# A change to a kernel

A Trainium2 kernel in Tile. Each change is traced through the code before it is run; then its result is given, and at the end why.

## The inputs

From the reference program:

~~~python
D_MODEL = 1024
BATCH = 1
SEQ = 512
DEPTH = 2
GRID_W = 64
CTX_LEN = 256
N_EVEN = (DEPTH + 1) // 2
N_ODD = DEPTH // 2
MLA_HEADS = 8
MLA_Q_RANK = 384
MLA_KV_RANK = 256
MLA_NOPE = 64
MLA_ROPE = 32
MLA_V = 64
MLA_QK = MLA_NOPE + MLA_ROPE
GQA_HEADS = 8
GQA_KV_HEADS = 2
GQA_DIM = 64
EVEN_SPLITS = (MLA_Q_RANK, MLA_KV_RANK, MLA_ROPE, GQA_HEADS * GQA_DIM,
               GQA_KV_HEADS * GQA_DIM, GQA_KV_HEADS * GQA_DIM)
EVEN_IN = sum(EVEN_SPLITS)
EVEN_MIX = MLA_HEADS * MLA_V + GQA_HEADS * GQA_DIM
MLSTM_HEADS = 8
MLSTM_QK = 64
MLSTM_V = 128
MLSTM_CONV = 3
MLSTM_CHUNK = 64
ODD_SPLITS = (2 * MLSTM_HEADS * MLSTM_QK, MLSTM_HEADS * MLSTM_V, MLSTM_HEADS * MLSTM_V, 4 * MLSTM_HEADS)
ODD_IN = sum(ODD_SPLITS)
D_FF = 2816
FFN_CONV = 3
Q_BLOCK = 128
ROPE_THETA = 10000.0
EPS = 1e-6
CHUNK = 64
N_A_LAYERS = DEPTH // 2
N_B_LAYERS = DEPTH - N_A_LAYERS
D_RNN = D_MODEL
N_LRU_BLOCKS = 8
LRU_BLOCK = D_RNN // N_LRU_BLOCKS
CONV_WIDTH = 4
LRU_C = 8.0
N_HEADS = 8
def setup_inputs(seed=0):
    out = dict(first_inputs(seed))
    for name, value in second_inputs(seed + 1).items():
        if name != "x":
            out[name + "_2"] = value
    return out
def setup_inputs(seed=0):
    import zlib
    import numpy as np
    out = dict(_drawn_inputs(seed))
    spreads = {}
    factors = {'norm1_g': 3.262,
     'ffn_conv_b': 7.068,
     'mla_qa_g': 8.0,
     'mla_kva_g': 7.062,
     'mla_q_g': 8.0,
     'mla_k_g': 8.0,
     'gqa_q_g': 8.0,
     'gqa_k_g': 8.0,
     'ml_conv_b': 7.579,
     'ml_out_g': 2.991,
     'ffn1_norm_2': 4.966,
     'ffn2_norm_2': 5.804,
     'mix_norm_2': 3.497,
     'rec_b_a_2': 8.0,
     'rec_b_x_2': 8.0,
     'kv_norm_2': 4.44,
     'k_norm_2': 8.0,
     'q_norm_2': 8.0,
     'lambda_q1_2': 6.787,
     'lambda_q2_2': 12.041,
     'sub_norm_2': 131.707}
    for name, (base, spread) in spreads.items():
        noise = np.random.default_rng([zlib.crc32(name.encode()), seed]).standard_normal(out[name].shape)
        drawn = base * np.exp(spread * noise) if base else spread * noise
        out[name] = __import__('jax').numpy.asarray(drawn.astype(out[name].dtype))
    for name, factor in factors.items():
        out[name] = (out[name] * factor).astype(out[name].dtype)
    return out
~~~

## The kernel

This version passes the check below. Parts that the changes do not touch are left out, as marked.

~~~python
import math
from contextlib import ExitStack
import numpy as np
import concourse.bacc as _bacc
import concourse.bass as bass
import concourse.tile as tile
from concourse import mybir
from concourse.bass_utils import run_bass_kernel_spmd
from concourse.masks import make_identity
F32 = mybir.dt.float32
F32R = mybir.dt.float32r
AF = mybir.ActivationFunctionType
# ... lines 13 to 16 left out
P = 128
D = 1024
NK = 8
T = 512
TC = 256
TT = T + TC
DFF = 2816
NFF = 22
EPS = 1e-6
NF = DFF // P
GROUPS = ((0, 6), (6, 6), (12, 5), (17, 5))
# ... lines 28 to 36 left out
def colblock(w, c0, n=P):
    return w[:, c0:c0 + n].rearrange("(k p) n -> p k n", p=P)
class Stream:
    def __init__(self, nc, pool, nst, nhl):
        self.nc, self.pool, self.nst, self.nhl = nc, pool, nst, nhl
        self.req, self.i, self.nd, self.ns = [], 0, 0, 0
        self.st, self.hl = {}, {}
    def add(self, key, ap, raw=False):
        self.req.append((key, ap, raw))
# ... lines 46 to 48 left out
        t = self.pool.tile([P, 1024], F32, tag="ws", bufs=self.nst, name=f"ws{j}")
# ... lines 50 to 58 left out
        h = self.pool.tile([P, 1024], F32R, tag="wh", bufs=self.nhl, name=f"wh{j}")
        l = self.pool.tile([P, 1024], F32R, tag="wl", bufs=self.nhl, name=f"wl{j}")
        self.nc.scalar.activation(h[:, :n], t[:, :n], AF.Copy)
        self.nc.vector.tensor_tensor(l[:, :n], t[:, :n], h[:, :n], ALU.subtract)
        self.hl[j] = tuple(z[:, :n].rearrange("p (a b) -> p a b", b=b) for z in (h, l))
# ... lines 64 to 80 left out
    def get(self, key, held=0):
        i = self.i
        assert self.req[i][0] == key, (self.req[i][0], key)
        self.i += 1
        self.advance(i, held)
        return self.hl.pop(i)
class Kernel:
    def __init__(self, tc, I, es):
        self.tc, self.nc, self.I, self.es = tc, tc.nc, I, es
        nc = self.nc
        self.cp = es.enter_context(tc.tile_pool(name="cp", bufs=1))
        self.wp = es.enter_context(tc.tile_pool(name="wp", bufs=1))
# ... lines 93 to 99 left out
        self.ws = Stream(nc, self.wp, 3, 4)
        self.ada_plan, self.ada_run = [], []
    def nm(self, s="t"):
        self.uid += 1
        return f"{s}_{self.uid}"
    def pool(self, name, side=None):
        s = ExitStack()
        p = s.enter_context(self.tc.tile_pool(name=name, bufs=1, side=side))
        return s, p
    def psum(self, **bufs):
        if self.psx is not None:
            self.psx.close()
        self.psx = ExitStack()
        self.ps = self.psx.enter_context(self.tc.tile_pool(name=self.nm("ps"), bufs=1, space=PSUM))
        self.pbufs = bufs or dict(E=1, M=2)
    def bank(self, tag):
        p, n = (self.ps2, 2) if tag == "D" else (self.ps, self.pbufs[tag])
        return p.tile([P, 2, 512] if tag in "DET" else [P, 512], F32, tag=tag, bufs=n, name=self.nm(tag))
    def dbl(self):
        self.nd += 1
        return self.bank("E" if "E" in self.pbufs and self.nd % 3 == 0 else "D")
    def mps(self):
        return self.bank("M")
    def tmp(self, n, dt=F32, tag=None, bufs=2):
        return self.tp.tile([P, n], dt, tag=tag or f"t{n}", bufs=bufs, name=self.nm("t"))
    def consts(self):
# ... lines 126 to 128 left out
        self.ones = cp.tile([P, P], F32, name="ones")
# ... lines 130 to 132 left out
    def vectors(self):
# ... lines 134 to 139 left out
        for name, n in VECS:
# ... lines 141 to 146 left out
            done = 0
# ... lines 148 to 171 left out
    def v(self, name, i, n=1):
        o = self.vo[name] + i
        return self.VC[:, o:o + n]
    def mm3(self, out, w, k, x, sl, start, stop, nk):
        nc = self.nc
        wh, wl = w
        xh, xl = x
# ... lines 179 to 181 left out
    def split(self, hi, lo, src, eng="v", scale=None):
        nc = self.nc
        if scale is None:
            nc.scalar.activation(hi, src, AF.Copy)
            (nc.vector if eng == "v" else nc.gpsimd).tensor_tensor(lo, src, hi, ALU.subtract)
        else:
            nc.scalar.activation(hi, src, AF.Copy, scale=scale)
            nc.vector.scalar_tensor_tensor(lo, src, scale, hi.bitcast(F32), ALU.mult, ALU.subtract)
    def fm(self, outs, w, x, nk=NK, k0=0, kw=0, first=True, last=True):
        nc = self.nc
        wh, wl = w
        xh, xl = x
        for k in range(nk):
            a = first and k == 0
            z = last and k == nk - 1
            for o, s in outs:
                nc.tensor.matmul(o, wh[:, kw + k], xh[:, k0 + k, s], start=a, stop=False)
            for o, s in outs:
# ... lines 200 to 209 stand in the diff
            nc.scalar.activation(acc, x, AF.Square)
            return
        t = self.tmp(T, tag="sq")
# ... lines 213 to 221 stand in the diff
        m = self.tmp(8, tag="rc")
        nc.vector.tensor_scalar(m[:, :nt], q[:, :2 * nt].rearrange("p (t u) -> p t u", u=2)[:, :, 0],
                                1.0 / dim, eps, ALU.mult, ALU.add)
        r = self.tmp(8, tag="rr", bufs=4)
        nc.gpsimd.tensor_tensor(r[:, :nt], m[:, :nt], self.mhalf[:, :nt], ALU.pow)
        return r
    def diag(self, r, nt):
        d = self.tmp(TT, tag="diag", bufs=1)
        dv = d[:, :nt * P].rearrange("p (t q) -> p t q", q=P)
        self.nc.vector.tensor_tensor(dv, self.ident.unsqueeze(1).to_broadcast([P, nt, P]),
                                     r[:, :nt].unsqueeze(2).to_broadcast([P, nt, P]), ALU.mult)
        return d
    def rbcast(self, d, nt, out):
# ... lines 235 to 237 left out
    def acts512(self):
        p = self.p512
        return (p.tile([P, NK, T], F32R, tag="ah", bufs=2, name=self.nm("ah")),
                p.tile([P, NK, T], F32R, tag="al", bufs=2, name=self.nm("al")))
    class Deferred:
        pass
    def deferred(self, gname, g0, eps=EPS):
# ... lines 245 to 247 left out
        d.eps = eps
        d.acc = self.p512.tile([P, T], F32, tag="acc", bufs=1, name=self.nm("acc"))
        d.rB = None
        return d
    def feed(self, d, n, stats=True):
        g = self.v(d.g[0], d.g[1] + n)
        self.split(d.x[0][:, n], d.x[1][:, n], self.xT[:, n], scale=g)
        if stats:
            self.sq_acc(d.acc, self.xT[:, n], n, n == NK - 1)
# ... lines 257 to 262 left out
    def stat2(self, d):
        d.rB = self.p512.tile([P, T], F32, tag="rB", bufs=1, name=self.nm("rB"))
        self.rbcast(d.dg, 4, d.rB)
    def plan_swiglu(self, key, wg, wu, wd):
        for gi, (m0, nm) in enumerate(GROUPS):
# ... lines 268 to 273 left out
    def plan_down(self, key, gi, wd):
        m0, nm = GROUPS[gi]
        for n in range(NK):
            self.ws.add((key, "d", gi, n), colblock(wd[m0 * P:(m0 + nm) * P], n * P))
    def down512(self, key, gi, hs, scale, on_x=None):
        nc = self.nc
        m0, nm = GROUPS[gi]
        for n in range(NK):
            wh, wl = self.ws.get((key, "d", gi, n))
            q = self.mps()
            for k in range(nm):
                hh, hl = hs[m0 + k]
# ... lines 286 to 296 left out
                self.hp.tile([P, w], F32R, tag="hl", bufs=n, name=self.nm("hl")))
    def swiglu(self, key, d, on_x):
        nc = self.nc
        hs = {}
        sl = slice(0, T)
        for gi, (m0, nm) in enumerate(GROUPS):
# ... lines 303 to 322 left out
    def nat(self, key, nreq, x, tiles, outs, off=0, hooks={}, ada=0):
        nc = self.nc
        xh, xl = x
        for j in range(nreq):
            if j in hooks:
                hooks[j]()
            wh, wl = self.ws.get((key, j))
# ... lines 330 to 339 left out
    def plan_nat(self, key, w, c0, n, kc, hooks={}, ada=0):
        nk = w.shape[0] // P
# ... lines 342 to 346 left out
    def rec_consts(self):
# ... lines 348 to 350 left out
        y, w, s, s2, acc, e = t
# ... lines 352 to 370 left out
        I, ws = self.I, self.ws
# ... lines 372 to 385 left out
    def plan_wout(self, key, w):
        for j in range(4):
            self.ws.add((key, 0, j), w[j * 256:(j + 1) * 256, 0:512].rearrange("(k p) n -> p k n", p=P))
        for n in range(4, NK):
            self.ws.add((key, n), colblock(w, n * P))
    def wout_k(self, key, x, k):
        nc = self.nc
        if k == 0:
            self.wo = [d[:, i] for d in (self.bank("D"), self.bank("D")) for i in range(2)]
        if k % 2 == 0:
            self.ww = self.ws.get((key, 0, k // 2))
        wh, wl = (w[:, k % 2] for w in self.ww)
        xh, xl = x
        for n in range(4):
            s = slice(n * P, (n + 1) * P)
# ... lines 401 to 413 stand in the diff
        sl = slice(0, T)
        R = rp.tile([P, NK, T], F32, name="R")
        X = rp.tile([P, NK, T], F32, name="X")
        def gates(m):
            w = (self.ws.get(("ra", m)), self.ws.get(("rx", m), 1))
            q = self.dbl()
            for i in range(2):
                self.fm([(q[:, i], sl)], w[i], self.rx_hl[m % 2], nk=1)
            nc.scalar.activation(R[:, m], q[:, 0], AF.Sigmoid, bias=self.v("rec_b_a_2", m))
            g = self.tmp(T, tag="tb")
            nc.scalar.activation(g, q[:, 1], AF.Sigmoid, bias=self.v("rec_b_x_2", m))
            nc.gpsimd.tensor_tensor(X[:, m], X[:, m], g, ALU.mult)
        xh = [rp.tile([P, 1, T], F32R, name=f"rxh{i}") for i in range(2)]
        xl = [rp.tile([P, 1, T], F32R, name=f"rxl{i}") for i in range(2)]
        self.rx_hl = list(zip(xh, xl))
        for m in range(NK):
# ... lines 430 to 441 left out
            cw = [self.v("rec_conv_w_2", 8 * j + m) for j in range(4)]
# ... lines 443 to 449 left out
        A = p5.tile([P, NK, T], F32, tag="al", bufs=2, name="A")
# ... lines 451 to 468 left out
        hl = self.acts512()
# ... lines 470 to 478 left out
        def evac(n, q):
            nc.vector.tensor_tensor(self.xT[:, n], q, self.xT[:, n], ALU.add)
            on_x(n)
# ... lines 482 to 485 left out
    def bcast(self, ap, n, name, pool=None):
        t = (pool or self.cp).tile([P, n], F32, name=name)
        self.nc.gpsimd.dma_start(t, ap.partition_broadcast(P))
        return t
    def rope_loads(self, pool, cname, sname, n, nt, name):
        C = pool.tile([P, nt, n], F32, name=name + "C")
# ... lines 492 to 495 left out
    def rope_gain(self, tabs, gain, blocks):
        nc = self.nc
        C, S = tabs
        nt, n = C.shape[1], C.shape[2]
# ... lines 500 to 509 left out
    def rope(self, out, src, C, S, blocks, tag, out2=None):
# ... lines 511 to 522 left out
    def headms(self, src, h, n, ss, tag="sq", bufs=2):
# ... lines 524 to 533 left out
        I = self.I
# ... lines 535 to 541 left out
    def kv(self, d):
        nc, I = self.nc, self.I
        es, kp = self.pool("kp", "right")
# ... lines 545 to 547 left out
        C, S = self.rope_tables(kp, "rope2_c", "rope2_s", gk, 64, 4, 1, "kr2")
# ... lines 549 to 574 left out
        nc, cp, I = self.nc, self.cp, self.I
# ... lines 576 to 593 left out
        I = self.I
# ... lines 595 to 597 left out
    def diff(self, d, on_x):
        nc, I = self.nc, self.I
        p5 = self.p512
        es, ap = self.pool("ap", "right")
        Q = p5.tile([P, 8, 4, P], F32, tag="al", bufs=2, name="dfQ")
# ... lines 603 to 620 left out
        C, S = self.rope_tables(ap, "rope2_c", "rope2_s", gq, 64, 4, 1, "qr2")
        r2 = ap.tile([P, 4], F32, name="r2")
        r8 = ap.tile([P, 4], F32, name="r8")
        late = [None]
# ... lines 625 to 646 left out
        hl = self.acts512()
        units = [(h, i) for h in range(8) for i in range(4)]
        U = [dict(W=(i + 1) * P) for h, i in units]
# ... lines 650 to 700 left out
        def piece(h, p, b):
            if p == 0:
                q = st[h]["q"] = ap.tile([P, 2, T], F32R, tag="qs", bufs=2, name=self.nm("qs"))
            for t in range(4):
                src = Q[:, h, t] if p == 0 else kn[h][:, t, p - 1].rearrange("p u e -> p (u e)")
# ... lines 706 to 729 left out
            nc.vector.tensor_reduce(ss[:, :4], st[h].pop("sq"), AX.X, ALU.add)
# ... lines 731 to 745 left out
        def first(p):
# ... lines 747 to 749 left out
        for h in range(2):
# ... lines 751 to 757 left out
            for t in range(4):
                q = Q[:, h * 4:h * 4 + 4, t]
                src = o[t].rearrange("p (h n) -> p h n", n=P)
# ... lines 761 to 769 left out
        late[0] = None
        load(2)
        self.psum(A=1, B=2, V=1)
# ... lines 773 to 786 left out
        def evac(n, q):
            nc.vector.tensor_tensor(self.xT[:, n], q, self.xT[:, n], ALU.add)
            on_x(n)
# ... lines 790 to 792 left out
    def ada_consts(self):
# ... lines 794 to 801 left out
        self.A = [cp.tile([P, 48, 2], F32, name=f"ada{i}") for i in range(2)]
# ... lines 803 to 809 left out
    def plan_ada(self, n):
        for i in range(min(n, len(self.ada_plan))):
            layer, piece, h, j = self.ada_plan.pop(0)
# ... lines 813 to 816 left out
    def ada(self, n, flush=True):
        nc = self.nc
        for i in range(n):
            if not self.ada_run or self.ws.req[self.ws.i][0] != ("ada",) + self.ada_run[0]:
                return
            layer, piece, h, j = self.ada_run.pop(0)
# ... lines 823 to 838 left out
    def ada_flush(self):
        nc = self.nc
        for layer, piece, h, row in self.pending:
# ... lines 842 to 844 left out
            i = piece * 8 + h * 4
            b = self.v("ada_b", layer * 48 + i, 4)
            nc.vector.tensor_tensor(self.A[layer][:, i:i + 4], q[:, 0:8].rearrange("p (j u) -> p j u", u=2),
                                    b.unsqueeze(2).to_broadcast([P, 4, 2]), ALU.add)
        self.pending = []
    def mod(self, layer, piece, n, who):
        i = piece * 8 + n
        return self.A[layer][:, i, who:who + 1]
    def scale_cols(self, layer, piece, gname, name):
        t = self.cp.tile([P, 8, 2], F32, name=name)
        g = self.v(gname, layer * 8, 8).unsqueeze(2).to_broadcast([P, 8, 2])
# ... lines 856 to 875 stand in the diff
        wu, wd = I["ffn_w_up"][layer], I["ffn_w_down"][layer]
        for gi, (m0, nm) in enumerate(GROUPS):
            for m in range(m0, m0 + nm):
                for i, kk in enumerate(("cg", "cu")):
                    self.ws.add((kk, layer, m), colblock(wu, i * DFF + m * P))
                    if 0 < m < NF - 1:
                        self.plan_ada(1)
                if m == m0 and gi:
                    self.plan_down(("cf", layer), gi - 1, wd)
        self.plan_down(("cf", layer), 3, wd)
    def conv3(self, out, src, w, b, n):
        nc = self.nc
# ... lines 888 to 894 stand in the diff
        W = TT if ctx else T
        key = ("cf", layer)
        for gi, (m0, nm) in enumerate(GROUPS):
            for m in range(m0, m0 + nm):
                q = self.dbl()
                if ctx:
                    c = [self.mps() for i in range(1 if m else 2)]
                    c = [c[i % len(c)][:, i * TC:(i + 1) * TC] for i in range(2)]
                jobs = []
                for i, kk in enumerate(("cg", "cu")):
# ... lines 905 to 917 stand in the diff
                self.conv3(a[:, lat], q[:, 0], cw, cb, T)
                if ctx:
                    self.conv3(a[:, cs], c[0], cw, cb, TC)
                nc.scalar.activation(a[:, :W], a[:, :W], AF.Silu)
                nc.vector.tensor_tensor(a[:, lat], a[:, lat], q[:, 1], ALU.mult)
                if ctx:
                    nc.vector.tensor_tensor(a[:, cs], a[:, cs], c[1], ALU.mult)
# ... lines 925 to 951 stand in the diff
    def plan_start(self):
        self.ada_jobs((0, 1, 0), (0, 0, 0), (0, 1, 1), (0, 0, 1), (0, 2), (0, 4), (0, 3))
        self.plan_ada(8)
    def start(self, x, raw, pool):
# ... lines 956 to 959 left out
        def sq(t):
            h = raw[:, t].rearrange("p (u n) -> p u n", u=2)
            s0, s1 = self.tmp(T, tag="sq"), self.tmp(T, tag="ta")
            nc.scalar.activation(s0, h[:, 0], AF.Square, accum_out=ss[:, t, 0:1])
# ... lines 964 to 981 left out
    def start_half(self, x, raw, h):
# ... lines 983 to 988 left out
        ts = {}
# ... lines 990 to 996 left out
        def parts(i):
            self.split(x[0][:, 4 * h + i], x[1][:, 4 * h + i], ts.pop(i))
        self.pipeline(4, ((0, affine), (1, parts)))
    def plan_attn(self):
        I = self.I
# ... lines 1002 to 1018 left out
    def pipeline(n, stages, tail=None):
        for u in range(n + max(l for l, _ in stages)):
            for lag, f in stages:
                if 0 <= u - lag < n:
                    f(u - lag)
            if tail is not None and u >= n:
                tail(u - n)
# ... lines 1026 to 1037 left out
    def attn(self):
        nc, I = self.nc, self.I
# ... lines 1040 to 1042 left out
        esO, pO = self.pool("attO", "right")
# ... lines 1044 to 1052 left out
        M = pM.tile([P, 6, 384], F32, name="rawM")
        es7, p7 = self.pool("p7", "left")
        x = (p7.tile([P, NK, TT], F32R, name="x7h"), p7.tile([P, NK, TT], F32R, name="x7l"))
# ... lines 1056 to 1129 left out
        esg, pg = self.pool("attg", "left")
# ... lines 1131 to 1156 left out
                qs = pg.tile([P, 2, TT], F32R, tag="qs", bufs=2, name=self.nm("qs"))
# ... lines 1158 to 1201 left out
        def run(prep, scores, value, sc, c0):
# ... lines 1203 to 1205 left out
            U = [dict(W=768 if t < 4 else 256) for h, t in units]
# ... lines 1207 to 1286 left out
        Q = pN.tile([P, 6, 8, 96], F32, name="mq")
# ... lines 1288 to 1290 left out
        late = None
        for t in range(6):
# ... lines 1293 to 1295 left out
            for k in range(3):
                wh, wl = w[k][0][:, 0], w[k][1][:, 0]
# ... lines 1298 to 1309 left out
            late = lambda t=t, r8=r8: nc.vector.tensor_scalar(scM[:, t], r8, 96.0 ** -0.5, None, ALU.mult)
# ... lines 1311 to 1319 left out
        late = None
        for t in range(6):
            b = self.dbl()
            s = slice(t * P, (t + 1) * P)
            for k in range(2):
                wh, wl = w[k][0][:, 0], w[k][1][:, 0]
                for i in range(2):
                    cs = slice(i * 512, (i + 1) * 512)
# ... lines 1328 to 1333 left out
            sq = self.tmp(512, tag="sq")
            nc.scalar.activation(sq[:, 0:32], kr, AF.Square, accum_out=sr[:, 0:1])
            sq = self.tmp(512, tag="sq")
# ... lines 1337 to 1347 left out
            else:
                nc.vector.tensor_tensor(kp, krv, g_mk[:, 64:96].unsqueeze(1), ALU.mult)
            if late is not None:
                late()
            def late(t=t, r8=r8, kp=kp, bv=bv):
                nc.vector.tensor_tensor(K[:, t, :, 0:64], bv[:, :, 0], r8.unsqueeze(2).to_broadcast([P, 8, 64]),
                                        ALU.mult)
                nc.gpsimd.tensor_tensor(K[:, t, :, 64:96], kp.to_broadcast([P, 8, 32]),
                                        r8.unsqueeze(2).to_broadcast([P, 8, 32]), ALU.mult)
        late()
        esL.close()
        esm, pm = self.pool("attm", "right")
        run(prep_m, scores_m, lambda h, j: V[:, j, h], scM, 0)
        esm.close()
# ... lines 1362 to 1368 stand in the diff
        xh = ph.tile([P, NK, TT], F32R, name="aoxh")
        xl = ph.tile([P, NK, TT], F32R, name="aoxl")
        for t in range(6):
            b = self.dbl().rearrange("p a b -> p (a b)")
            for n in range(NK):
                nc.tensor.transpose(b[:, n * P:(n + 1) * P], self.O[:, t, n * P:(n + 1) * P], self.ident)
            o = slice(t * P, (t + 1) * P)
# ... lines 1376 to 1391 stand in the diff
        for t in range(6):
            w = self.ws.get(("x1", t))[:, 0]
            q = self.dbl().rearrange("p a b -> p (a b)")
            for n in range(NK):
                nc.tensor.transpose(q[:, n * P:(n + 1) * P], w[:, n * P:(n + 1) * P], self.ident)
            o = self.xT[:, :, t * P:(t + 1) * P] if t < 4 else self.cT[:, :, (t - 4) * P:(t - 3) * P]
            qv = q.rearrange("p (n s) -> p n s", s=P)
            if t % 2:
                nc.vector.tensor_copy(o, qv)
            else:
                nc.scalar.activation(o, qv, AF.Copy)
    def plan_mlstm(self, ada=()):
# ... lines 1404 to 1412 stand in the diff
            ws.add(("mo", c), colblock(w, 2048 + c * P))
        self.plan_wout("mw", I["ml_w_out"][0])
    def ml_gates(self, x, pg):
        nc, I = self.nc, self.I
        R = 40
        st = []
        w = self.ws.get(("mg",))
        for i in range(2):
            g = pg.tile([P, 8, 104], F32R, name=f"mgw{i}")
            nc.scalar.activation(g, self.ones.unsqueeze(1)[:, :, 0:104].to_broadcast([P, 8, 104]), AF.Copy, scale=0.0)
            for r, c in ((0, 8), (32, 24), (64, 0), (96, 16)):
                nc.scalar.activation(g[:, :, r:r + 8], w[i][:, :, c:c + 8].bitcast(F32), AF.Copy)
            st.append(g)
        q = self.dbl()
        self.fm([(q[0:104, 0], slice(0, T)), (q[0:104, 1, :TC], slice(T, TT))], st, x)
        bias = pg.tile([P, 2], F32, name="mgb")
# ... lines 1429 to 1439 left out
        nc.scalar.activation(e, e, AF.Ln, bias=1.0)
# ... lines 1441 to 1449 left out
        tot, m0 = pg.tile([R, 1], F32, name="mgt"), pg.tile([R, 1], F32, name="mgm0")
# ... lines 1451 to 1457 left out
        R4 = pg.tile([P, T], F32, name="mgR4")
# ... lines 1459 to 1463 left out
        nc.gpsimd.dma_start(self.Ud[0, :, 0:TC], U[0:8, T:])
        nc.gpsimd.dma_start(self.Ud[0, :, TC:], U[0:8, 0:T])
        nc.gpsimd.dma_start(self.Ud[1, :, 0:T], U[32:40, 0:T])
        nc.gpsimd.dma_start(self.Ud[1, :, T:], U[32:40, T:])
        return R4
    def ml_cols(self, R4, pool):
        nc = self.nc
        b = self.mps()
        for t in range(4):
            nc.tensor.transpose(b[:, t * P:(t + 1) * P], R4[:, t * P:(t + 1) * P], self.ident)
        bv = b.rearrange("p (t r) -> p t r", r=P)
        self.nM = pool.tile([P, 4, 40], F32, name="mlnM")
# ... lines 1476 to 1482 stand in the diff
        self.qd = self.dp.tile([4, P, T], F32, name="mqd")
        self.kd = self.dp.tile([4, P, TT], F32, name="mkd")
# ... lines 1485 to 1513 stand in the diff
            for t in range(6):
                v = pi.tile([P, 512], F32, tag="mvn", bufs=2, name=self.nm("mvn"))
                if t % 2:
                    nc.vector.tensor_copy(v, o[t])
                else:
# ... lines 1519 to 1526 stand in the diff
        units = [(h, j) for h in range(8) for j in range(4)]
        U = [dict(c=TC + P * j, Wf=TC + P * (j + 1), Wb=P * (4 - j) + TC) for h, j in units]
        def til(shape, tag, bufs, dt=F32, pool=None):
            return (pool or mp).tile(shape, dt, tag=tag, bufs=bufs, name=self.nm(tag))
        def load(h):
# ... lines 1532 to 1535 left out
            s["kf"] = self.tmp(TT, tag="ca", bufs=3)
# ... lines 1537 to 1588 left out
        def M(u):
# ... lines 1590 to 1609 left out
        def Tr(u):
# ... lines 1611 to 1613 left out
            for t in range(6):
                src = f[:, t * P:(t + 1) * P] if t <= j + 2 else b[:, (t - j - 2) * P:(t - j - 1) * P]
# ... lines 1616 to 1651 left out
        def at(k, f, dh=0):
# ... lines 1653 to 1657 left out
        for c in range(8):
            q = self.dbl()[:, 0]
            w = self.ws.get(("mo", c))
            if c in ahead:
                ahead[c]()
            if c == 7:
                dms = [self.ws.spare(t) for t in ("wh", "wl")]
                masks(0)
            self.fm([(q, slice(0, T))], w, x)
            v = self.tmp(T, tag="tb")
            nc.scalar.activation(v, q, AF.Sigmoid)
            nc.gpsimd.dma_start(self.od[c], v)
# ... lines 1670 to 1677 stand in the diff
        self.pipeline(len(units), ((3, CpA), (4, Ev), (-2, decay), (0, at(0, keysH, 1)), (0, at(1, queriesH, 1)),
                                   (10, last(n6h)), (5, last(n2)), (0, M), (0, at(1, keysL, 1)),
                                   (0, at(2, queriesL, 1)), (8, last(n3)), (12, last(n6l)), (1, R),
# ... lines 1681 to 1694 stand in the diff
        def plan_sw(key, f, layer):
            self.plan_swiglu(key, I[f % "gate"][layer], I[f % "up"][layer], I[f % "down"][layer])
        self.plan_start()
        self.plan_attn()
        self.plan_cffn(0, ada=((0, 5), (1, 1), (1, 0), (1, 2), (1, 4)))
# ... lines 1700 to 1709 left out
        esO = self.attn()
        def openx():
            self.px = es.enter_context(tc.tile_pool(name="px", bufs=1))
            self.xT = self.px.tile([P, NK, T], F32, name="xT")
# ... lines 1714 to 1741 stand in the diff
        ffn(lambda: self.swiglu("a", d, lambda n: self.feed(d2, n)))
        d3 = self.deferred("ffn2_norm_2", 0)
        self.rec(d2, lambda n: self.feed(d3, n))
        d4 = self.deferred("kv_norm_2", 0)
        d5 = self.deferred("ffn1_norm_2", 8)
        d5.acc = d4.acc
        def both(n):
            self.feed(d4, n)
            self.feed(d5, n, False)
        ffn(lambda: self.swiglu("b", d3, both))
# ... lines 1752 to 1754 left out
        ffn(lambda: self.swiglu("c", d5, lambda n: self.feed(d6, n)))
        d7 = self.deferred("ffn2_norm_2", 8)
        self.diff(d6, lambda n: self.feed(d7, n))
        ffn(lambda: self.swiglu("d", d7, None))
        for t in range(4):
            for h in range(2):
                q = self.mps()
                for n in range(4):
                    nc.tensor.transpose(q[:, n * P:(n + 1) * P], self.xT[:, h * 4 + n, t * P:(t + 1) * P], self.ident)
                o = self.tmp(T, tag="ta" if h else "tb")
                if h:
                    nc.vector.tensor_copy(o, q)
# ... lines 1767 to 1810 stand in the diff
    a = ang.astype(np.float64)
    return np.cos(a).astype(np.float32), (np.sin(a) * sg).astype(np.float32)
def axial(n_tokens, rot):
    rows = n_tokens // 64
# ... lines 1815 to 1819 left out
    return cos_sin(np.concatenate([ar, ar, ac, ac], axis=-1), np.concatenate([-np.ones(nf), np.ones(nf)] * 2))
def const_inputs():
    ang = np.arange(T, dtype=np.float32)[:, None] * inv_freq(np.arange(0, 64, 2), 64)[None, :]
    c2, s2 = cos_sin(np.concatenate([ang, ang], axis=-1), np.concatenate([-np.ones(32), np.ones(32)]))
# ... lines 1824 to 1852 left out
~~~

## The check

Each version is built for the chip and then run in the instruction-level simulator with its race detector on. The run must end, and the outputs must be finite and agree with the reference within bounds. A version can fail by a data race, a semaphore race, a deadlock, NaN or inf, wrong values, a read of memory that it has not written, or a refusal by the build. The simulator fills memory that was never written with NaN and refuses most reads of bytes that still belong to an earlier tile. Tile gives a tile its slot at its first write; tiles of one tag take their slots in the order in which the code first writes them, while other ready work may be reordered; a deadlock over slots is found when the kernel is built.

## Change 1, to the kernel above

~~~diff
--- before.py
+++ after.py
@@ -200,10 +200,13 @@
                 nc.tensor.matmul(o, wh[:, kw + k], xl[:, k0 + k, s], start=False, stop=False)
             for o, s in outs:
                 nc.tensor.matmul(o, wl[:, kw + k], xh[:, k0 + k, s], start=False, stop=z)
-    def fm_side(self, jobs, x, nk=NK):
-        for k in range(nk):
-            for outs, w in jobs:
-                self.fm(outs, w, x, 1, k, k, k == 0, k == nk - 1)
+    def fm_side(self, jobs, x, hook):
+        for p in range(len(jobs[0][0])):
+            for k in range(NK):
+                if p == 0 and k == NK // 2:
+                    hook()
+                for outs, w in jobs:
+                    self.fm(outs[p:p + 1], w, x, 1, k, k, k == 0, k == NK - 1)
     def sq_acc(self, acc, x, n, last):
         nc = self.nc
         if n == 0:
@@ -213,9 +216,9 @@
         nt = x.shape[-1]
         nc.scalar.activation(t[:, :nt], x, AF.Square)
         (nc.vector if last else nc.gpsimd).tensor_tensor(acc, acc, t[:, :nt], ALU.add)
-    def rcols(self, acc, nt, eps=EPS, dim=D):
-        nc = self.nc
-        q = self.mps()
+    def rcols(self, acc, nt, eps=EPS, dim=D, tag="M"):
+        nc = self.nc
+        q = self.bank(tag)
         for t in range(nt):
             nc.tensor.matmul(q[:, 2 * t:2 * t + 2], acc[:, t * P:(t + 1) * P], self.ones[:, :2],
                              start=True, stop=True)
@@ -401,13 +404,16 @@
             nc.tensor.matmul(self.wo[n], wh[:, s], xh[:, k], start=k == 0, stop=False)
             nc.tensor.matmul(self.wo[n], wh[:, s], xl[:, k], start=False, stop=False)
             nc.tensor.matmul(self.wo[n], wl[:, s], xh[:, k], start=False, stop=k == NK - 1)
-    def wout_end(self, key, x, evac):
+    def wout_end(self, key, x, evac, last_two=None):
         for n in range(4):
             evac(n, self.wo[n])
-        for n in range(4, NK):
+        for n in range(4, NK - 2 if last_two else NK):
             q = self.mps()
             self.fm([(q, slice(0, T))], self.ws.get((key, n)), x)
             evac(n, q)
+        if last_two:
+            w = [self.ws.get((key, n), n - NK + 2) for n in (NK - 2, NK - 1)]
+            last_two(lambda i, s, q: self.fm([(q, s)], w[i], x))
     def rec(self, d, on_x):
         nc, tc = self.nc, self.tc
         es, rp = self.pool("rp", "right")
@@ -856,20 +862,42 @@
         self.nc.vector.scalar_tensor_tensor(t, self.A[layer][:, piece * 8:piece * 8 + 8], 1.0, g, ALU.add, ALU.mult)
         return t
     def parts(self, ctx):
-        r = [(0, slice(0, T), self.xT)]
+        r = [(0, slice(0, T), lambda n: self.xT[:, n])]
         if ctx:
-            r.append((1, slice(T, TT), self.cT))
+            r.append((1, slice(T, TT), lambda n: self.cT[:, n]))
         return r
-    def mod_sq(self, acc, n, ctx):
-        nc = self.nc
-        for who, s, x in self.parts(ctx):
-            if n == 0:
-                nc.scalar.activation(acc[:, s], x[:, n], AF.Square)
-            else:
-                w = s.stop - s.start
-                t = self.tmp(T, tag="sq")
-                nc.scalar.activation(t[:, :w], x[:, n], AF.Square)
-                (nc.vector if n == NK - 1 else nc.gpsimd).tensor_tensor(acc[:, s], acc[:, s], t[:, :w], ALU.add)
+    def halves(self, ctx):
+        if ctx:
+            return self.parts(True)
+        return [(0, s, lambda n, s=s: self.xT[:, n, s]) for s in (slice(0, TC), slice(TC, T))]
+    def add_to(self, part, n, q, layer, piece):
+        who, s, x = part
+        self.nc.vector.scalar_tensor_tensor(x(n), q, self.mod(layer, piece, n, who), x(n), ALU.mult, ALU.add)
+    def mod_sq(self, part, n):
+        nc = self.nc
+        who, s, x = part
+        acc = self.acc[:, s]
+        if n == 0:
+            nc.scalar.activation(acc, x(n), AF.Square)
+            return
+        w = s.stop - s.start
+        t = self.tmp(T, tag="sq")
+        nc.scalar.activation(t[:, :w], x(n), AF.Square)
+        (nc.vector if n == NK - 1 else nc.gpsimd).tensor_tensor(acc, acc, t[:, :w], ALU.add)
+    def last_two(self, ctx, mm, add, mid, on_x):
+        qs = []
+        for p, part in enumerate(self.halves(ctx)):
+            w = part[1].stop - part[1].start
+            for i in range(2):
+                q = (self.mps() if p else self.bank("D")[:, 0])[:, :w]
+                mm(i, part[1], q)
+                qs.append((part, NK - 2 + i, q))
+            if p:
+                mid()
+            for part, n, q in qs:
+                add(part, n, q)
+                on_x(part, n)
+            qs = []
     def plan_cffn(self, layer, ada=()):
         self.ada_jobs(*ada)
         I = self.I
@@ -888,7 +916,7 @@
         nc.scalar.activation(out, src, AF.Identity, bias=b, scale=w[1])
         nc.vector.scalar_tensor_tensor(out[:, 1:n], src[:, 0:n - 1], w[0], out[:, 1:n], ALU.mult, ALU.add)
         nc.vector.scalar_tensor_tensor(out[:, 0:n - 1], src[:, 1:n], w[2], out[:, 0:n - 1], ALU.mult, ALU.add)
-    def cffn(self, layer, x, ctx, on_x):
+    def cffn(self, layer, x, ctx, on_x, z, mid):
         nc = self.nc
         hs = {}
         lat, cs = slice(0, T), slice(T, TT)
@@ -905,13 +933,15 @@
                     outs = [(q[:, i], lat)]
                     if ctx:
                         outs.append((c[i], cs))
+                    elif m == 0:
+                        outs = [(q[:, i, h[1]], h[1]) for h in self.halves(False)]
                     jobs.append((outs, self.ws.get((kk, layer, m), i if m == 0 else 0)))
                     if m:
                         self.fm(*jobs[-1], x)
                         if m < NF - 1:
                             self.ada(1, False)
                 if m == 0:
-                    self.fm_side(jobs, x)
+                    self.fm_side(jobs, x, z.late)
                 a = self.tmp(TT, tag="ca", bufs=3)
                 cw = [self.v("ffn_conv_w", layer * 66 + j * 22 + m) for j in range(3)]
                 cb = self.v("ffn_conv_b", layer * 22 + m)
@@ -925,27 +955,34 @@
                 hs[m] = self.htiles(W)
                 self.split(hs[m][0], hs[m][1], a[:, :W], eng="p")
                 if m == m0 and gi:
-                    self.cdown(layer, gi - 1, hs, ctx, on_x)
-        self.cdown(layer, 3, hs, ctx, on_x)
-    def cdown(self, layer, gi, hs, ctx, on_x):
+                    self.cdown(layer, gi - 1, hs, ctx, on_x, mid)
+        self.cdown(layer, 3, hs, ctx, on_x, mid)
+    def cdown(self, layer, gi, hs, ctx, on_x, mid):
         nc = self.nc
         self.ada_flush()
         m0, nm = GROUPS[gi]
-        for n in range(NK):
-            wh, wl = self.ws.get((("cf", layer), "d", gi, n))
+        key = ("cf", layer)
+        def mm(w, outs):
+            for k in range(nm):
+                for i, (u, h) in enumerate(((0, 0), (0, 1), (1, 0))):
+                    for o, s in outs:
+                        nc.tensor.matmul(o, w[u][:, k], hs[m0 + k][h][:, s], start=k == 0 and i == 0,
+                                         stop=k == nm - 1 and i == 2)
+        split = gi == 3 and mid is not None
+        parts = self.parts(ctx)
+        for n in range(NK - 2 if split else NK):
+            w = self.ws.get((key, "d", gi, n))
             q = self.dbl()
-            outs = [(q[:, 0], slice(0, T))]
-            if ctx:
-                outs.append((q[:, 1, :TC], slice(T, TT)))
-            for k in range(nm):
-                for i, (w, h) in enumerate(((wh, 0), (wh, 1), (wl, 0))):
-                    for o, s in outs:
-                        nc.tensor.matmul(o, w[:, k], hs[m0 + k][h][:, s], start=k == 0 and i == 0,
-                                         stop=k == nm - 1 and i == 2)
-            for (who, s, xt), (o, _) in zip(self.parts(ctx), outs):
-                nc.vector.scalar_tensor_tensor(xt[:, n], o, self.mod(layer, 5, n, who), xt[:, n], ALU.mult, ALU.add)
-            if gi == 3:
-                on_x(n)
+            outs = [(q[:, i, :s.stop - s.start], s) for i, (who, s, x) in enumerate(parts)]
+            mm(w, outs)
+            for p, (o, _) in zip(parts, outs):
+                self.add_to(p, n, o, layer, 5)
+                if gi == 3:
+                    on_x(p, n)
+        if split:
+            w = [self.ws.get((key, "d", gi, n), n - NK + 2) for n in (NK - 2, NK - 1)]
+            self.last_two(ctx, lambda i, s, q: mm(w[i], [(q, s)]), lambda p, n, q: self.add_to(p, n, q, layer, 5),
+                          mid, on_x)
     def x_tile(self, t):
         I = self.I
         return I["x"][0, t * P:(t + 1) * P, :] if t < 4 else I["ctx"][0, (t - 4) * P:(t - 3) * P, :]
@@ -1362,7 +1399,7 @@
         esN.close()
         self.O = O
         return esO, esC
-    def attn_out(self, esO, openx, px):
+    def attn_out(self, esO, openx, mid, done):
         nc = self.nc
         openx()
         eh, ph = self.pool("aoh", "left")
@@ -1376,16 +1413,21 @@
             self.split(xh[:, :, o], xl[:, :, o], b.rearrange("p (n q) -> p n q", q=P))
         for e in esO:
             e.close()
-        for n in range(NK):
-            wh, wl = self.ws.get(("ao", n))
-            q = self.dbl() if n else self.bank("D")
+        parts = self.parts(True)
+        for n in range(NK - 2):
+            w = self.ws.get(("ao", n))
+            q = self.bank("D")
             outs = ((q[:, 0], slice(0, T)), (q[:, 1, :TC], slice(T, TT)))
-            self.fm(outs, (wh, wl), (xh, xl))
+            self.fm(outs, w, (xh, xl))
             if n == 0:
                 self.load_x1()
-            for (who, s, xt), (o, _) in zip(self.parts(True), outs):
-                nc.vector.scalar_tensor_tensor(xt[:, n], o, self.mod(0, 2, n, who), xt[:, n], ALU.mult, ALU.add)
-            px(n)
+            for p, (o, _) in zip(parts, outs):
+                self.add_to(p, n, o, 0, 2)
+                self.mod_sq(p, n)
+        w = [self.ws.get(("ao", n), n - NK + 2) for n in (NK - 2, NK - 1)]
+        self.last_two(True, lambda i, s, q: self.fm([(q, s)], w[i], (xh, xl)),
+                      lambda p, n, q: self.add_to(p, n, q, 0, 2), mid, self.mod_sq)
+        done()
         eh.close()
     def load_x1(self):
         nc = self.nc
@@ -1404,9 +1446,10 @@
         I, ws = self.I, self.ws
         self.ada_jobs(*((1, p) for p in ada))
         w = I["ml_w_in"][0]
-        ws.add(("mg",), colblock(w, 3072, 32))
         for c in (4, 5, 6, 7, 0, 1, 2, 3):
             ws.add(("mqk", c), colblock(w, c * P))
+            if c == 5:
+                ws.add(("mg",), colblock(w, 3072, 32))
         for h in range(2):
             self.plan_nat(("mv", h), w, 1024 + h * 512, 512, 2, ada=2)
         for c in range(8):
@@ -1476,7 +1519,7 @@
         self.em = pool.tile([P, 4, 40], F32, name="mlem")
         nc.vector.tensor_scalar(self.nM, bv[:, :, 0:40], -1.0, None, ALU.mult)
         nc.scalar.activation(self.em, bv[:, :, 64:104], AF.Exp, scale=-1.0)
-    def ml_in(self, x, es7, on_x):
+    def ml_in(self, x, es7, z, openx):
         nc, I = self.nc, self.I
         es, pi = self.pool("mli", "right")
         esg, pg = self.pool("mlg", "right")
@@ -1485,29 +1528,37 @@
         self.vd = self.dp.tile([TT, D], F32, name="mvd")
         self.od = self.dp.tile([8, P, T], F32, name="mod")
         lat, cs = slice(0, T), slice(T, TT)
-        R4 = self.ml_gates(x, pg)
-        for c in (4, 5, 6, 7, 0, 1, 2, 3):
-            isk = c >= 4
+        conv_w = lambda c: [self.v("ml_conv_w", j * 8 + c) for j in range(3)]
+        def job(c, held=0):
             q = self.dbl()
-            outs = [(q[:, 0], lat)] + ([(q[:, 1, :TC], cs)] if isk else [])
-            self.fm(outs, self.ws.get(("mqk", c)), x)
+            outs = [(q[:, 0], lat)] + ([(q[:, 1, :TC], cs)] if c >= 4 else [])
+            return outs, self.ws.get(("mqk", c), held)
+        def post(c, outs):
             a = pg.tile([P, TT], F32, tag="mca", bufs=2, name=self.nm("mca"))
-            cw = [self.v("ml_conv_w", j * 8 + c) for j in range(3)]
-            cb = self.v("ml_conv_b", c)
-            self.conv3(a[:, lat], q[:, 0], cw, cb, T)
-            W = T
-            if isk:
-                self.conv3(a[:, cs], q[:, 1, :TC], cw, cb, TC)
-                W = TT
+            W = TT if len(outs) == 2 else T
+            for o, s in outs:
+                self.conv3(a[:, s], o, conv_w(c), self.v("ml_conv_b", c), s.stop - s.start)
             nc.scalar.activation(a[:, :W], a[:, :W], AF.Silu)
-            if isk:
+            if c >= 4:
                 nc.gpsimd.dma_start(self.kd[c - 4, :, TC:], a[:, lat])
                 nc.gpsimd.dma_start(self.kd[c - 4, :, 0:TC], a[:, cs])
             else:
                 nc.gpsimd.dma_start(self.qd[c], a[:, :W])
-            if c == 5:
+        first = [job(4), job(5, 1)]
+        self.fm_side(first, x, z.late)
+        self.esc.close()
+        self.acc = self.px.tile([P, T], F32, name="accm")
+        for c in (4, 5):
+            post(c, first[c - 4][0])
+        R4 = self.ml_gates(x, pg)
+        for c in (6, 7, 0, 1, 2, 3):
+            outs, w = job(c)
+            self.fm(outs, w, x)
+            post(c, outs)
+            if c == 2:
                 self.ml_cols(R4, self.px)
         esg.close()
+        self.psum()
         for h in range(2):
             o = self.six()
             self.nat(("mv", h), 4, x, range(6), o, ada=2)
@@ -1519,8 +1570,8 @@
                     nc.scalar.activation(v, o[t], AF.Copy)
                 r = (t + 2) % 6 * P
                 nc.gpsimd.dma_start(self.vd[r:r + P, h * 512:(h + 1) * 512], v)
-        self.ml_heads(x, es, pi, es7, on_x)
-    def ml_heads(self, x, esi, pi, es7, on_x):
+        return self.ml_heads(x, es, pi, es7, openx)
+    def ml_heads(self, x, esi, pi, es7, openx):
         nc = self.nc
         esp, pp = self.pool("mlp", "left")
         st = [dict() for h in range(8)]
@@ -1670,8 +1721,9 @@
         esi.close()
         es7.close()
         self.psum(T=1, V=1, B=1)
+        eso, po = self.pool("mlo", "right")
+        hl = (po.tile([P, NK, T], F32R, name="mhlh"), po.tile([P, NK, T], F32R, name="mhll"))
         es, mp = self.pool("mlh", "right")
-        hl = (mp.tile([P, NK, T], F32R, name="mhlh"), mp.tile([P, NK, T], F32R, name="mhll"))
         decay(0)
         decay(1)
         S_(0)
@@ -1681,14 +1733,21 @@
                                    (0, at(1, masks, 1)), (9, last(n4)), (-1, S_), (2, Tr), (3, PV), (9, last(n5)),
                                    (0, at(2, load, 2)), (3, at(3, load_v, 2)), (4, last(load_o))),
                       lambda i: self.wout_k("mw", hl, min(i, 6)) if i < 6 or i == 8 else None)
-        self.psum()
-        def evac(n, q):
-            nc.vector.scalar_tensor_tensor(self.xT[:, n], q, self.mod(1, 2, n, 0), self.xT[:, n], ALU.mult, ALU.add)
-            on_x(n)
-        self.wout_k("mw", hl, NK - 1)
-        self.wout_end("mw", hl, evac)
         es.close()
         esp.close()
+        self.psum(M=2, A=2)
+        part = self.parts(False)[0]
+        def evac(n, q):
+            self.add_to(part, n, q, 1, 2)
+            self.mod_sq(part, n)
+        self.wout_k("mw", hl, NK - 1)
+        z = self.mod_norm(1, 4, 3, "norm2_g", False)
+        self.wout_end("mw", hl, evac, lambda mm: self.last_two(False, mm, lambda p, n, q: self.add_to(p, n, q, 1, 2),
+                                                               lambda: z.stats(0), self.mod_sq))
+        x5 = openx()
+        z.run(x5)
+        eso.close()
+        return x5, z
     def main(self, out):
         nc, tc, es, I = self.nc, self.tc, self.es, self.I
         f1, f2 = "ffn1_w_%s_2", "ffn2_w_%s_2"
@@ -1714,28 +1773,30 @@
             self.esc, pc = self.pool("pc", "left")
             self.cT = pc.tile([P, NK, TC], F32, name="cT")
             self.acc = pc.tile([P, TT], F32, name="accm")
-        self.attn_out(esO, openx, lambda n: self.mod_sq(self.acc, n, True))
-        es7, p7 = self.pool("p7b", "right")
-        x7 = (p7.tile([P, NK, TT], F32R, name="x7h"), p7.tile([P, NK, TT], F32R, name="x7l"))
+        z = self.mod_norm(0, 4, 3, "norm2_g", True)
+        x7 = []
+        def done():
+            es7, p7 = self.pool("p7b", "right")
+            x7[:] = p7.tile([P, NK, TT], F32R, name="x7h"), p7.tile([P, NK, TT], F32R, name="x7l"), es7
+            z.run(x7)
+        self.psum(M=2, A=2)
+        self.attn_out(esO, openx, lambda: z.stats(0), done)
         esh, self.hp = self.pool("hp0", "right")
-        self.mod_norm(x7, 0, 4, 3, "norm2_g", True)
-        self.psum(M=2, A=2)
-        self.cffn(0, x7, True, lambda n: self.mod_sq(self.acc, n, True))
-        self.psum()
+        z1 = self.mod_norm(1, 1, 0, "norm1_g", True)
+        self.cffn(0, x7[:2], True, self.mod_sq, z, lambda: z1.stats(0))
         esh.close()
-        self.mod_norm(x7, 1, 1, 0, "norm1_g", True)
-        self.esc.close()
-        self.acc = self.px.tile([P, T], F32, name="accm")
-        self.ml_in(x7, es7, lambda n: self.mod_sq(self.acc, n, False))
-        self.p512 = es.enter_context(tc.tile_pool(name="p512", bufs=1))
+        z1.run(x7)
+        def open5():
+            self.p512 = es.enter_context(tc.tile_pool(name="p512", bufs=1))
+            return self.acts512()
+        x5, z = self.ml_in(x7[:2], x7[2], z1, open5)
         def ffn(f):
             eh, self.hp = self.pool(self.nm("hp"), "right")
             f()
             eh.close()
-        x5 = self.acts512()
-        self.mod_norm(x5, 1, 4, 3, "norm2_g", False)
         d = self.deferred("ffn1_norm_2", 0)
-        ffn(lambda: self.cffn(1, x5, False, lambda n: self.feed(d, n)))
+        ffn(lambda: self.cffn(1, x5, False, lambda p, n: self.feed(d, n), z, None))
+        self.psum()
         self.rec_consts()
         self.lam_consts()
         d2 = self.deferred("mix_norm_2", 0)
@@ -1767,44 +1828,63 @@
                 else:
                     nc.scalar.activation(o, q, AF.Copy)
                 nc.sync.dma_start(out[0, t * P:(t + 1) * P, h * T:(h + 1) * T], o)
-    def mod_norm(self, x, layer, psc, psh, gname, ctx):
-        nc = self.nc
-        nt = 6 if ctx else 4
-        parts = self.parts(ctx)
-        W = nt * P
-        r = self.rcols(self.acc, nt)
-        a = self.scale_cols(layer, psc, gname, f"a{layer}{psc}")
-        d = self.tmp(TT, tag="diag", bufs=1)
-        q = self.dbl()
-        rB = q.rearrange("p a b -> p (a b)")
-        for t0, t1 in ((0, 4), (4, nt))[:len(parts)]:
-            s, n = slice(t0 * P, t1 * P), t1 - t0
-            nc.vector.tensor_tensor(d[:, s].rearrange("p (t q) -> p t q", q=P),
+    def mod_norm(self, layer, psc, psh, gname, ctx):
+        z = Kernel.Deferred()
+        nc = self.nc
+        halves = self.halves(ctx)
+        z.r, z.d, ts = {}, {}, {}
+        def stats(i):
+            s = halves[i][1]
+            if i == 0:
+                z.a = self.scale_cols(layer, psc, gname, f"a{layer}{psc}")
+            z.r[i] = self.rcols(self.acc[:, s], (s.stop - s.start) // P, tag="MA"[i == 0])
+        def diags(i):
+            s = halves[i][1]
+            n = (s.stop - s.start) // P
+            if i == 0:
+                z.full = self.tmp(TT, tag="diag", bufs=1)
+            nc.vector.tensor_tensor(z.full[:, s].rearrange("p (t q) -> p t q", q=P),
                                     self.ident.unsqueeze(1).to_broadcast([P, n, P]),
-                                    r[:, t0:t1].unsqueeze(2).to_broadcast([P, n, P]), ALU.mult)
-            nc.tensor.matmul(rB[:, s], self.ones, d[:, s], start=True, stop=True)
-        on_pool = (1, 3, 5)
-        ts = {}
-        def scaled(n):
-            ts[n] = t = self.tmp(TT, tag="ca", bufs=3)
-            for who, s, src in parts:
-                nc.vector.scalar_tensor_tensor(t[:, s], src[:, n], a[:, n, who:who + 1], rB[:, s], ALU.mult, ALU.mult)
-        def high(n):
-            t, hi = ts[n], x[0][:, n, :W]
-            for who, s, _ in parts:
-                nc.scalar.activation(t[:, s] if n in on_pool else hi[:, s], t[:, s], AF.Identity,
-                                     bias=self.mod(layer, psh, n, who))
-            if n in on_pool:
-                nc.scalar.activation(hi, t[:, :W], AF.Copy)
-        def low(n):
-            t, hi, lo = ts.pop(n), x[0][:, n, :W], x[1][:, n, :W]
-            if n in on_pool:
-                nc.gpsimd.tensor_tensor(lo, t[:, :W], hi, ALU.subtract)
-                return
-            for who, s, _ in parts:
-                nc.vector.scalar_tensor_tensor(lo[:, s], t[:, s], self.mod(layer, psh, n, who), hi[:, s].bitcast(F32),
-                                               ALU.add, ALU.subtract)
-        self.pipeline(NK, ((0, scaled), (0, high), (1, low)))
+                                    z.r[i][:, :n].unsqueeze(2).to_broadcast([P, n, P]), ALU.mult)
+        def bcast(i):
+            s = halves[i][1]
+            z.d[i] = q = self.bank("A")[:, :s.stop - s.start]
+            nc.tensor.matmul(q, self.ones, z.full[:, s], start=True, stop=True)
+        def chunks(i, x, ns):
+            who, s, src = halves[i]
+            w = s.stop - s.start
+            on_pool = (1, 3, 5)
+            def scaled(n):
+                ts[n] = t = self.tmp(TT, tag="ca", bufs=3)[:, :w]
+                nc.vector.scalar_tensor_tensor(t, src(n), z.a[:, n, who:who + 1], z.d[i], ALU.mult, ALU.mult)
+            def high(n):
+                t, hi, sh = ts[n], x[0][:, n, s], self.mod(layer, psh, n, who)
+                if n in on_pool:
+                    nc.scalar.activation(t, t, AF.Identity, bias=sh)
+                    nc.scalar.activation(hi, t, AF.Copy)
+                else:
+                    nc.scalar.activation(hi, t, AF.Identity, bias=sh)
+            def low(n):
+                t, hi, lo = ts.pop(n), x[0][:, n, s], x[1][:, n, s]
+                if n in on_pool:
+                    nc.gpsimd.tensor_tensor(lo, t, hi, ALU.subtract)
+                else:
+                    nc.vector.scalar_tensor_tensor(lo, t, self.mod(layer, psh, n, who), hi.bitcast(F32),
+                                                   ALU.add, ALU.subtract)
+            self.pipeline(len(ns), tuple((l, lambda u, f=f: f(ns[u])) for l, f in ((0, scaled), (0, high), (1, low))))
+        def run(x):
+            z.x = x
+            diags(0)
+            bcast(0)
+            stats(1)
+            chunks(0, x, (0, 1, 2, 3))
+            diags(1)
+            chunks(0, x, (4, 5, 6, 7))
+        def late():
+            bcast(1)
+            chunks(1, z.x, tuple(range(NK)))
+        z.stats, z.run, z.late = stats, run, late
+        return z
 def inv_freq(k, n):
     return (10000.0 ** (-k.astype(np.float64) / n)).astype(np.float32)
 def cos_sin(ang, sg):
~~~

### Trace

1. Hunks in order.
- `fm_side`: loops parts outside k and calls a hook at p=0, k=4.
- `rcols`: bank tag becomes a parameter.
- `wout_end`: gains `last_two`, with weight gets held 0 and 1.
- `parts`, `halves`, `add_to`, `mod_sq`, `last_two`: lambdas over xT/cT. Part 0 uses D banks and part 1 uses M banks.
- `cffn`, `cdown`: the m=0 jobs are split by part, and where `mid` is given group 3's last two n go through `last_two`.
- `attn_out`: D banks only, plus `mid` and `done`.
- `plan_mlstm`, `ml_in`: `mg` moves after c=5, chunks 4 and 5 run side by side, esc closes later, `ml_cols` moves to c=2, and `psum()` comes after esg.
- `ml_heads`: hl moves to pool `mlo`, and p512 opens inside.
- `main` and `mod_norm`: stats, run and late phases on A banks.

2. PSUM totals. D is [P,2,512] fp32, 2 banks times 2 slots, 4 banks. `psum(M=2, A=2)` adds four one-bank slots, 8 in all. "E" is absent, so `dbl` always returns D.

3. Does `load_x1` inside n=0 of `attn_out` deadlock? The n=0 `q` holds one D slot until `add_to`, after `load_x1`'s six D tiles. They need only the other slot in turn, because each is read out by its own copy. The base had the same shape: q came from `bank("D")` and at least four of the six `dbl` results were D. A slot comes from the free ones at first write, so this proceeds.

4. `last_two(True, ...)` in `attn_out`. With p=0, two D banks take columns 0:512 for n=6 and n=7, then `add` and `mod_sq` run on part 0. With p=1, two M banks take 256 columns, then `mid` issues `stats(0)`, which reads `acc[:, 0:512]`. Part 0's last accumulate was emitted in the previous trip, so the read has all eight terms and Tile orders it. `qs = []` stops a double add. Part 1 is then added, and `done` runs `stats(1)` on `acc[:, 512:768]` afterwards. Both halves are complete when read.

5. Banks of one norm: `"MA"[i == 0]` gives "A" for stats 0 and "M" for stats 1. A tiles: stats(0), then bcast(0), then bcast(1). The third needs stats(0)'s tile, whose reader `tensor_scalar` came much earlier. M tiles: two in `last_two`, one for stats(1), then two for `c` at m=0, and each earlier one has its readers emitted. No cycle.

6. `fm_side` at layer 0: jobs are `[(q[:, i], lat), (c[i], cs)]`. For p=0, k=0..3 both jobs read only columns 0:512 of x, which `run` wrote for n=0..7 (`(0, 1, 2, 3)` then `(4, 5, 6, 7)`). At k=4 `late` issues bcast(1) and all eight context chunks. p=1 then reads columns 512:768, all written earlier in code. Every read has its writer first.

7. Does the split at layer 1 break accumulation? `q[:, i, 0:256]` and `q[:, i, 256:512]` share a bank. The Trainium skill says that a `first_mm` clears the whole bank's bits but not its data, so only an open group is hurt. Here part 0 finishes with k=7 before part 1 starts with k=0, and the two jobs use different banks. The hook's matmul goes to an A bank. The finished columns keep their data.

8. Weight stream with four wh/wl slots. `job(4)` is held 0, `job(5, 1)` held 1; `n - NK + 2` yields 0 and 1 for n=6 and 7. That is the convention of `self.ws.get(("rx", m), 1)`. No get occurs inside `mid` or `late` while two weights are live. Request order is 4, 5, mg, 6, 7, 0..3. Gets are job 4, job 5, `ml_gates`, then 6, 7, 0..3, so the key assert holds. `advance` is left out.

9. Are ada values ready at the new earlier use? z1's scale is piece (1,1). `plan_cffn(0)` has five pieces, and m=1..20 gives 40 ada calls; `ada_flush` at the head of `cdown(3)` precedes `mid`. For layer 1, pieces 3 and 4 precede `wout_end`: 4 is in that set, while the list for 3 is not printed, but the nat phases where `plan_mlstm`'s jobs run come before. Piece (0,4) belongs to `plan_start`, and no ada call stands in `attn_out`, before or after the change, so its values are settled by then.

10. Names. `mod_norm` is called before `openx` creates xT, but `lambda n: self.xT[:, n]` is evaluated only at use. `x7[:] = ..., es7` makes three entries; `x7[:2]` unpacks in `fm`, and `z1.run` indexes 0 and 1. `z.x` is set in `run` before `late`.

11. cT lifetime: z1's `late` reads cT inside `fm_side`, and `self.esc.close()` follows it. stats(1) read the old acc in `run`. The new `accm` comes after the close and is first written by `mod_sq` with n=0. D banks: `first` holds both until the two `post` calls, and `ml_gates` asks only afterwards.

12. Pool nesting. p7b (right) opens after esO closes, and esh above it closes first. In `ml_heads`, mlo lies below mlh, `es.close()` precedes `eso.close()`, and mlp (left) closes before p512 opens. `wout_k(7)` reads hl from mlo after mlh is gone, which moving hl allows; its accumulators are D tiles outside the closed `ps`.

13. Space in `done`: aoh and p7b coexist, 49152 B each. The stream takes 11 x 4096 = 45056 B, xT 16384, cT 8192, acc 3072. That makes 171008 B, leaving about 42 KB of 208 KiB for cp, tp and the other tiles of px. The printed temporaries (ca 9 KiB, diag 3, sq/ta/tb about 12) take 24 KiB, and cp holds small vectors. The full total cannot be formed from the printed lines. The passing cffn already put hp0 beside p7b, and seven live hidden pairs of 6 KiB are 42 KiB, a similar load.

14. `chunks`: `ca` has 3 slots and lag 1 keeps 2 live. `diag` has one slot; z.full is last read by bcast(1), and no other diag tile is printed between. Each `scalar_tensor_tensor` has at most one PSUM tensor input; the gpsimd subtract uses only SBUF.

15. Weighing: the riskiest new access is p=1 of `fm_side` reading columns normalised in the hook; it is closed by `if p == 0 and k == NK // 2`, which emits the writes first. The space in step 13 and the unseen stream code remain small doubts. Forecast: the version passes.

Verdict before the run: it passes the check (chance of passing: 80 in 100).

### Result

The version passed the check.

## Why change 1 passed

A near version deadlocked:

~~~text
DeadlockException: Deadlock detected!
Tile ws80_6089 (needed by I-6090, InstDMACopy from kernel.py::51) is waiting for a slot of tag 'ws' of pool 'wp' (bufs=3); all of that tag's slots are held by ws77_5828, ws78_5891, ws79_5897.
Tile M_1160_6009 (needed by I-6010, InstMatmult from kernel.py::223) is waiting for a slot of tag 'M' of pool 'ps_1125' (bufs=2); all of that tag's slots are held by M_1158_5957, M_1159_5982.
If the tiles on a line above must be live at the same time, raise bufs= for their tag or give some of them another tag.
  line 1929, in kernel: with tile.TileContext(nc) as tc:
~~~

From that version to this one:

~~~diff
--- before.py
+++ after.py
@@ -217,7 +217,7 @@
         nc.scalar.activation(t[:, :nt], x, AF.Square)
         (nc.vector if last else nc.gpsimd).tensor_tensor(acc, acc, t[:, :nt], ALU.add)
-    def rcols(self, acc, nt, eps=EPS, dim=D):
-        nc = self.nc
-        q = self.mps()
+    def rcols(self, acc, nt, eps=EPS, dim=D, tag="M"):
+        nc = self.nc
+        q = self.bank(tag)
         for t in range(nt):
             nc.tensor.matmul(q[:, 2 * t:2 * t + 2], acc[:, t * P:(t + 1) * P], self.ones[:, :2],
@@ -1838,5 +1838,5 @@
             if i == 0:
                 z.a = self.scale_cols(layer, psc, gname, f"a{layer}{psc}")
-            z.r[i] = self.rcols(self.acc[:, s], (s.stop - s.start) // P)
+            z.r[i] = self.rcols(self.acc[:, s], (s.stop - s.start) // P, tag="MA"[i == 0])
         def diags(i):
             s = halves[i][1]
~~~

The easiest place to break is the moment when `stats(0)` asks for a PSUM bank. `mid` runs while both M slots hold the part-1 products of n=6 and n=7, and their readers, the adds, are emitted only after `mid` returns. With `psum(M=2, A=2)` a third M tile there has no slot. `tag="MA"[i == 0]` gives `stats(0)` an A bank, which is free. `stats(1)` keeps M, but it is emitted after those adds.

In the near version `rcols` always took `self.mps()`. The message names exactly this: `M_1160_6009`, needed by matmul I-6010, waits while `M_1158_5957` and `M_1159_5982` hold the tag. The ids fit `attn_out`: 24 matmuls separate consecutive products, and the names used since `ps_1125` count up to 1158 there.

The rule comes from the message: a tile waits while all slots of its tag are held. Why the scheduler could not run the adds first is not stated. The Vector read of M_1160 stands before them in code order, which is likely what held them back. The stalled `ws80_6089` is likely a consequence. The deadlock was found while building, so nothing reached a chip.

The trace in hindsight. The forecast was right. Step 5 decided it: it placed `stats(0)` on A by `"MA"[i == 0]` and counted the M tiles with their readers emitted. It did not say that an M bank would deadlock there, although step 4 had set out the order of `mid` and the adds. Step 15 named a different access, the hook in `fm_side`, as the riskiest.

No step's conclusion is false. The summary in step 1 is too broad where it puts the norm phases on A banks and `attn_out` on D banks only: `stats(1)` and part 1 of `last_two` take M banks, as steps 4 and 5 say. Recounted: 11 x 4096 = 45056 B, the sum of 171008 B, and 40 ada calls for m=1..20 all hold.

The result settles the space doubt in step 13 and, for this check, that of the weight stream in step 8. Steps 8, 9 and 13 rested partly on left-out lines: `advance`, the ada lists and jobs, and the cp and tp totals.

To carry over. When a callback is inserted between filling PSUM tiles and reading them out, count the tiles of its tag that are still unread at that point against `bufs`. Check that the callback takes its own tile from another tag if none is free.
